# A change to a kernel

A Trainium2 kernel in raw Bass for eight cores. Each change is traced through the code before it is run; then its result is given, and at the end why.

## The inputs

From the reference program:

~~~python
D_MODEL = 1024
BATCH = 8
SEQ = 8192
DEPTH = 2
DEC_BATCH = 8
DEC_SEQ = 4096
PAST_LEN = 128
ATT_GROUPS = ((128, 1), (512, 4), (2048, 16))
ATT_HEADS = 8
ATT_HEAD_DIM = 64
ATT_GROUP_WIDTH = ATT_HEADS * ATT_HEAD_DIM
ATT_QKV_WIDTH = len(ATT_GROUPS) * 3 * ATT_GROUP_WIDTH
ROPE_DIM = ATT_HEAD_DIM // 4
ROPE_THETA = 500000.0
MLSTM_HEADS = 4
MLSTM_QK_DIM = D_MODEL // (2 * MLSTM_HEADS)
MLSTM_V_DIM = D_MODEL // MLSTM_HEADS
MLSTM_CHUNK = 128
MLSTM_IN_WIDTH = 2 * MLSTM_HEADS * MLSTM_QK_DIM + 2 * MLSTM_HEADS * MLSTM_V_DIM + 4 * MLSTM_HEADS
FFN_HIDDEN = int(math.ceil(8 * D_MODEL / 3 / 256)) * 256
N_MIXERS = 2
RMS_EPS = 1e-6
kernel_name = "hybrid_dilated_attn_mlstm_encoder"
def setup_inputs(seed: int = 0) -> dict:
    key = jax.random.key(seed)
    ks = iter(jax.random.split(key, 40))
    nrm = lambda shape, s=1.0: s * jax.random.normal(next(ks), shape, jnp.float32)
    dense = lambda fi, fo, s=1.0: nrm((fi, fo), s * fi ** -0.5)
    gain = lambda n: 1.0 + nrm((n,), 0.02)
    H = MLSTM_HEADS
    b_gates = jnp.concatenate([nrm((H,), 0.1), 3.0 + nrm((H,), 0.5), nrm((H,), 0.1), 3.0 + nrm((H,), 0.5)])
    return {
        "x_prompt": nrm((BATCH, SEQ, D_MODEL)),
        "x_sample": nrm((DEC_BATCH, DEC_SEQ, D_MODEL)),
        "c_prompt": nrm((BATCH, D_MODEL)),
        "c_sample": nrm((DEC_BATCH, D_MODEL)),
        "l0_ada_w": dense(D_MODEL, 6 * D_MODEL, 0.5),
        "l0_ada_b": nrm((6 * D_MODEL,), 0.02),
        "l0_norm1": gain(D_MODEL),
        "l0_attn_w_qkv": dense(D_MODEL, ATT_QKV_WIDTH),
        "l0_attn_w_o": dense(ATT_GROUP_WIDTH, D_MODEL),
        "l0_norm2": gain(D_MODEL),
        "l0_ffn_w_gu": dense(D_MODEL, 2 * FFN_HIDDEN),
        "l0_ffn_w_down": dense(FFN_HIDDEN, D_MODEL),
        "l1_ada_w": dense(D_MODEL, 6 * D_MODEL, 0.5),
        "l1_ada_b": nrm((6 * D_MODEL,), 0.02),
        "l1_norm1": gain(D_MODEL),
        "l1_mlstm_w_in": dense(D_MODEL, MLSTM_IN_WIDTH),
        "l1_mlstm_b_gates": b_gates,
        "l1_mlstm_head_norm": gain(MLSTM_HEADS * MLSTM_V_DIM),
        "l1_mlstm_w_out": dense(MLSTM_HEADS * MLSTM_V_DIM, D_MODEL),
        "l1_norm2": gain(D_MODEL),
        "l1_ffn_w_gu": dense(D_MODEL, 2 * FFN_HIDDEN),
        "l1_ffn_w_down": dense(FFN_HIDDEN, D_MODEL),
        "final_norm": gain(D_MODEL),
    }
~~~

## The kernel

This version passes the check below. Parts that the changes do not touch are left out, as marked.

~~~python
import numpy as np
from contextlib import ExitStack
import concourse.bass as bass
import concourse.mybir as mybir
from concourse.bass_utils import run_bass_kernel_spmd
F32 = mybir.dt.float32
BF16 = mybir.dt.bfloat16
AF = mybir.ActivationFunctionType
ALU = mybir.AluOpType
D = 1024
NK = 8
TT = 512
# ... lines 13 to 27 left out
class V:
    __slots__ = ("ap", "dep")
    def __init__(self, ap, dep):
        self.ap = ap
        self.dep = dep
# ... lines 33 to 41 left out
def _deps_of(xs):
    out = []
    for x in xs:
        if x is None or isinstance(x, (int, float)):
# ... lines 46 to 68 left out
class Prog:
    CE = ("pe", "act", "dve", "pool")
    ALLE = ("pe", "act", "dve", "pool", "sp")
    def __init__(self, nc):
# ... lines 73 to 75 left out
        self.cnt = {e: 0 for e in self.CE}
# ... lines 77 to 79 left out
        for q, n in (("sp", 28), ("pool", 20), ("act", 2)):
# ... lines 81 to 115 left out
    def blocker(self, rec):
        for d in rec.deps:
            mine = None
            for r, w in d.pend:
                if r is rec:
# ... lines 121 to 124 left out
            if mine is not None:
                return mine
        return None
    def emit(self, rec):
        if rec.done:
            return
        while True:
            b = self.blocker(rec)
            if b is None:
# ... lines 134 to 136 left out
        for d in rec.deps:
            d.pend = [x for x in d.pend if x[0] is not rec]
# ... lines 139 to 153 left out
    def run(self, threads):
# ... lines 155 to 157 left out
        live = [x for x in live if x[1] is not END]
        while live:
# ... lines 160 to 166 left out
            for r in q:
# ... lines 168 to 172 left out
                if self.blocker(r) is not None:
# ... lines 174 to 178 left out
                if best is None or t < bt:
                    best, bt = r, t
            if hit is not None:
# ... lines 182 to 184 left out
            for x in live:
# ... lines 186 to 199 left out
                if best is None or t < bt:
                    best, bt = x, t
            if step is None:
                if best is None:
# ... lines 204 to 207 left out
                assert best is not None, "nothing can go on"
# ... lines 209 to 213 left out
            if step[1] is END:
                live.remove(step)
    def _waits(self, eng, reads, writes, is_dma):
        need = {}
        def add(tok):
# ... lines 219 to 221 left out
        for d in reads:
            if d.w is not None:
                add(d.w)
        for d in writes:
            if d.w is not None and not (eng == "pe" and d.w[2] == "pe"):
                add(d.w)
            for k, (v_, e_) in d.r.items():
                if eng == "pe" and e_ == eng:
                    continue
                add((k, v_, e_))
# ... lines 232 to 264 left out
    def dma(self, q, out, in_, more=(), turn=False, after=(), gates=()):
        reads = [d for d in (in_.dep, *more) if not d.const]
        writes = [out.dep, *gates]
        dur = 0.55 if q == "pool" else 0.1
        after = list(after)
        self.later(q, lambda: self._dma(q, out, in_, reads, writes, dur, turn, after), reads, writes + after, dur)
# ... lines 271 to 308 left out
    def flush(self):
        nc = self.nc
        with nc.Block() as block:
            regs = {"pe": block.tensor, "act": block.scalar, "dve": block.vector,
                    "pool": block.gpsimd, "sp": block.sync}
            for e in self.ALLE:
# ... lines 315 to 318 left out
                def body(engine, ops=ops):
                    for waits, fn, sem, inc in ops:
                        for k, v_ in waits:
                            engine.wait_ge(k, v_)
                        if fn is not None:
                            fn(engine).then_inc(sem, inc)
                regs[e](body)
    def act(self, out, in_, func, bias=None, scale=None, accum_out=None):
        kw = {}
        if bias is not None:
            kw["bias"] = _ap(bias)
        if scale is not None:
            kw["scale"] = _ap(scale)
        if accum_out is not None:
            kw["accum_out"] = _ap(accum_out)
        o, i = out.ap, in_.ap
        self.op("act", lambda e: e.activation(out=o, in_=i, func=func, **kw),
                [in_, bias, scale], [out, accum_out],
                0.2 + 0.82e-3 * _n(in_) + (0.19 if accum_out is not None else 0))
    def tt(self, eng, out, in0, in1, op, also=()):
        o, a, b = out.ap, in0.ap, in1.ap
        self.op(eng, lambda e: e.tensor_tensor(out=o, in0=a, in1=b, op=op), [in0, in1] + list(also), [out],
                self.cost(eng, out, in0, in1))
# ... lines 342 to 347 left out
    def ts(self, eng, out, in0, s1, op0, s2=None, op1=None):
        o, a = out.ap, in0.ap
        s1a, s2a = _ap(s1), _ap(s2)
        if op1 is None:
# ... lines 352 to 392 left out
class Phase:
    def __init__(self, P, name):
        self.P = P
# ... lines 396 to 401 left out
    def sb(self, shape, dt):
        self.n += 1
        h = self.es.enter_context(self.nc.sbuf_tensor(f"{self.name}_s{self.n}", list(shape), dt))
        return Tile(h)
# ... lines 406 to 409 left out
    def __exit__(self, et, ev, tb):
        if et is None:
# ... lines 412 to 423 left out
    def sb(self, shape, dt):
        n = (2 if dt == F32 else 1)
        for k in shape[1:]:
            n *= k
        ap = self.h[0:shape[0], self.o:self.o + n]
        self.o += (n + 31) // 32 * 32
        assert self.o <= self.h.shape[1]
        if dt == F32:
            ap = ap.bitcast(F32)
        if len(shape) == 3:
            ap = ap.rearrange("p (a b) -> p a b", a=shape[1])
        return Tile(ap)
class Ring:
    def __init__(self, items):
        self.items = items
        self.i = 0
    def peek(self):
        return self.items[self.i % len(self.items)]
    def next(self):
        x = self.items[self.i % len(self.items)]
        self.i = (self.i + 1) % len(self.items)
        return x
def rws(r0, n, d):
    return slice(r0, r0 + d * (n - 1) + 1, d)
# ... lines 448 to 472 left out
def build(S0, S1):
    nc = bass.Bass("TRN2", target_bir_lowering=False)
    T = S0 + S1
    NT = T // TT
    NJ = T // 128
    SEG = ((0, S0), (S0, S1))
    def seg_of_row(r0):
        return 0 if r0 < S0 else 1
# ... lines 481 to 521 left out
    P = Prog(nc)
# ... lines 523 to 531 left out
    def load_w(ph, wd, ncols, nk=NK, c0=0, k0=0):
# ... lines 533 to 540 left out
    def load_row(t, l, s, which):
        for hf in range(2):
            P.dma("sp", t[:, hf * 512:(hf + 1) * 512],
                  V(MOD[l][s:s + 1, which * D + hf * 512: which * D + (hf + 1) * 512].to_broadcast([128, 512]),
                    dMOD[l][which * 2 + hf]))
    def load_vrow(t, idx):
        P.dma("sp", t[:], V(vrow_d[0:1, idx * D:(idx + 1) * D].to_broadcast([128, D]), dIN))
    class Ada:
# ... lines 549 to 554 left out
        def load(self, l, cb):
            aap, adep = self.aw.next()
            br, gr = self.br.next(), self.gr.next()
            which = cb // 4
            P.dma("sp", V(aap, adep), V(adaw_d[l][:, cb * 256:(cb + 1) * 256].rearrange("(k p) f -> p k f", p=128), dIN))
            o = 5 * D + 6 * D * l + cb * 256
            P.dma("sp", br[:], V(vrow_d[:, o:o + 256], dIN))
            if which in (1, 4):
                o = (2 * l + (which == 4)) * D + (cb % 4) * 256
                P.dma("sp", gr[:], V(vrow_d[:, o:o + 256], dIN))
            return aap, adep, br, gr
        def gen(self, l, cbs):
            nxt = self.load(l, cbs[0])
            for i, cb in enumerate(cbs):
# ... lines 569 to 577 left out
                P.tt("dve", mr[:], V(pap, pr), br[:], ALU.add)
                if cb // 4 in (1, 4):
                    P.stt(mr[:], mr[:], 1.0, gr[:], ALU.add, ALU.mult)
                P.dma("pool", V(MOD[l][:, cb * 256:(cb + 1) * 256], dMOD[l][cb // 2]), mr[:])
    class Norm:
        def __init__(self, ph, rstd, nx=3, nh=2, ntmp=2):
# ... lines 584 to 593 left out
        def stats(self, x):
# ... lines 595 to 600 left out
            else:
                P.ts("dve", ss[:, 0:1], ss[:, 0:1], 1.0 / D, ALU.mult, EPS, ALU.add)
                P.tt("pool", ss[:, 1:2], ss[:, 0:1], nhalf[:], ALU.pow)
            return tmp, ss
        def go(self, x, out, dep):
# ... lines 606 to 608 left out
            P.tt("dve", h[:], tmp[:], self.sh[:], ALU.add)
            P.dma("sp", V(out, dep), h[:], turn=True)
    class ResAdd:
        def __init__(self, ring):
            self.t_r = ring
        def go(self, x, ps, row):
            t = self.t_r.next()
            P.tt("dve", t[:], V(ps.h[:].rearrange("p b f -> p (b f)"), ps), row[:], ALU.mult)
            P.tt("dve", x[:], x[:], t[:], ALU.add)
# ... lines 618 to 624 left out
    def all_pieces():
        out = []
        for s, (soff, S) in enumerate(SEG):
            for b in range(S // BLK[s]):
# ... lines 629 to 636 left out
                ablk[s, b] = sum(x[5] for x in ps)
# ... lines 638 to 642 left out
    class A2:
        def __init__(self, ph, s_, o, pc, nb, npe=3):
# ... lines 645 to 656 left out
        def deps(self, g, r0, n, d):
            return dQ[g][r0 // 128:(r0 + d * (n - 1)) // 128 + 1]
        def issue_loads(self, pc):
# ... lines 660 to 667 left out
            P.dma("sp", qT[:, :, 0:nq * 128], V(QKV[g][rws(rq, 128 * nq, d), 0:512], dIN),
                  self.deps(g, rq, 128 * nq, d), turn=True)
            def kv(r, n, i, u, half):
                dep = self.deps(g, r, n, d)
                c = u * 128 + (64 if half == 1 else 0)
                P.dma("sp", V(kT.h[:, :, c:c + n], kT.deps[i]), V(QKV[g][rws(r, n, d), 512:1024], dIN), dep, turn=True)
                if half is None:
                    P.dma("sp", V(v.h[:, u:u + n // 128, :], v.deps[i]),
                          V(QKV[g][rws(r, n, d), 1024:1544].rearrange("(i p) c -> p i c", p=128), dIN), dep)
                else:
                    P.dma("sp", V(v.h[half * 64:half * 64 + 64, u, :], v.deps[i]), V(QKV[g][rws(r, n, d), 1024:1544], dIN), dep)
# ... lines 679 to 698 left out
        def prep(self, pieces, made, more):
            for i, pc in enumerate(pieces):
                yield lambda: self.npv >= i - self.nb + 1
                if made is not None:
# ... lines 703 to 749 left out
        def pv(self, pieces):
            for i, pc in enumerate(pieces):
# ... lines 752 to 758 left out
                for n in range(nq):
# ... lines 760 to 762 left out
                    for hv in range(2):
# ... lines 764 to 766 left out
                        for hh in range(4):
                            h = 4 * hv + hh
# ... lines 769 to 774 left out
                        P.copy("act", osb[:, hv, :], o[:, 0:260])
# ... lines 776 to 780 left out
                    self.free.add(two[0][2])
                    if n == nq - 1:
                        self.free.add(two[1][2])
# ... lines 784 to 796 left out
    with Phase(P, "a") as ph:
        P.dma("sp", cT[:], V(cT_d.rearrange("p (k s) -> p k s", s=2), dIN))
# ... lines 799 to 814 left out
        for _ in range(2):
# ... lines 816 to 829 left out
        def ld(t):
            x = nm.x_r.next()
            cs = cs_r.next()
            P.dma("sp", x[:], V(xin[t * 128:(t + 1) * 128, :], dIN))
            P.dma("sp", cs[:], V(rope_d[t * 128:(t + 1) * 128, :], dIN))
            xs[t] = (x, cs)
        cnt = {"prep": 0, "main": 0, "ada": 0}
        def prep():
            for t in range(NJ):
                yield lambda: cnt["main"] >= t - 1
# ... lines 840 to 850 left out
        def main():
            for t in range(NJ):
# ... lines 853 to 856 left out
                for g in range(3):
# ... lines 858 to 875 left out
                    for c, e, op in ((0, 8, ALU.subtract), (8, 0, ALU.add)):
# ... lines 877 to 885 left out
                cnt["main"] = t + 1
# ... lines 887 to 891 left out
        def prep_after():
            yield lambda: cnt["ada"] >= 1
            yield from prep()
        pieces = all_pieces()
        def attend():
            yield lambda: cnt["ada"] == 2 and cnt["main"] >= 4
            cnt["att"] = 1
            old = [t for _, t in awt]
            cv = Carve(pre)
            for k in range(4):
                t = cv.sb([128, D], BF16)
                P.dma("pool", t[:], V(wo_d[k * 128:(k + 1) * 128, :], dIN), after=old)
                wo_t.append(t)
            mem_gu(0, 0, cv)
            load_gu(0, 0, old)
        cnt["att"] = 0
        P.run([prep_after(), ada_all(), attend(),
               *a2.threads(pieces, lambda r: cnt["att"] and cnt["main"] > r // 128, lambda: cnt["main"] < NJ), main()])
        pieces = pieces[a2.n:]
    for v_ in dOG.values():
        v_.clear()
    def f1_phase(l, reg):
        fa = l == 0
        nkc = 4 if fa else 8
        XI = xin if fa else XB
        wdt = None
        with Phase(P, f"f1_{l}") as ph:
            wot = wo_t if fa else wout_t
            if fa:
                mems = [None, ph, ph, ph]
            else:
                cpre = Carve(pre)
                mems = [None, cpre, ph, ph]
            nm = Norm(ph, "pow", nx=2, nh=2, ntmp=1)
            for q in range(1, 4):
# ... lines 927 to 942 stand in the diff
                tord = list(range(NT))
            else:
                hng = cpre.sb([128, D], F32)
                P.dma("sp", hng[:], V(hn_d, dIN))
                P.ts("dve", hng[:], hng[:], 0.5, ALU.mult)
                og_r = Ring([[ph.sb([128, D], F32) for _ in range(2)] for _ in range(1)])
                s4_r = Ring([ph.sb([128, 8], F32) for _ in range(2)])
                chain = Chain(ph, Ring([ph.ps([128, 4, 128], F32)]), Ring([ph.ps([128, 1, 512], F32)]),
# ... lines 951 to 957 stand in the diff
            xs = {}
            yts = {}
            hx = {}
            ctx = {}
            gate = {}
            def ld(n):
                j = jord[n]
                og = og_r.next()
                r = slice(j * 128, (j + 1) * 128)
                more, gates = (), ()
                if fa:
                    b = blk_of(j * 128)
                    if b not in gate:
                        gate[b] = Dep()
                        more, gates = dOG[b], [gate[b]]
                    else:
                        more = [gate[b]]
                for t_, src in zip(og, OG if fa else (HF, SO)):
                    P.dma("sp", t_[:], V(src[r, :], dIN), more, gates=gates)
                    if gates:
                        more, gates = [gate[b]], ()
                xs[n] = og
            def mix_a(og, ytm, n):
                P.tt("dve", og[0][:], og[0][:], og[1][:], ALU.add)
                P.tt("dve", og[0][:], og[0][:], og[2][:], ALU.add)
                rd = rd_r.next()
                a3 = og[0].h[:].rearrange("p (h c) -> p h c", c=65)
                P.recip(V(rd.h[:].unsqueeze(2), rd), V(a3[:, :, 64:65], og[0]))
                P.tt("dve", V(ytm.h[:].rearrange("p (h c) -> p h c", c=64), ytm), V(a3[:, :, 0:64], og[0]),
                     V(bcast(rd.h[:], 64), rd), ALU.mult)
            def mix_b(og, ytm, n):
                hf, so = og
                s4 = s4_r.next()
                h4 = hf.h[:].rearrange("p (h c) -> p h c", h=4)
                if n >= HEAD:
                    P.tt("dve", V(h4, hf), V(h4, hf), chain.outs.pop(n)[:, :, 0:256], ALU.add)
                P.act(so[:], so[:], AF.Tanh, scale=0.5)
                for h in range(4):
                    P.act(ytm[:, h * 256:(h + 1) * 256], hf[:, h * 256:(h + 1) * 256], AF.Square, accum_out=s4[:, h:h + 1])
                P.stt(so[:], so[:], 1.0, hng[:], ALU.add, ALU.mult)
                P.ts("dve", s4[:, 0:4], s4[:, 0:4], 1.0 / 256, ALU.mult, EPS, ALU.add)
                P.tt("pool", s4[:, 4:8], s4[:, 0:4], V(nhalf.h[:].to_broadcast([128, 4]), nhalf), ALU.pow)
                for h in range(4):
                    hs_ = slice(h * 256, (h + 1) * 256)
# ... lines 1002 to 1009 stand in the diff
                    if fa:
                        yield lambda: ablk[blk_of(jord[n] * 128)] == 0
                    ld(n)
            def mixer():
                for n in range(NJ):
                    yield lambda: n in xs and (fa or n < HEAD or n in chain.outs) and cnt["r"] >= n - 1
                    og = xs.pop(n)
                    ytm = ytm_r.next()
                    yT = yT_r.next()
                    (mix_a if fa else mix_b)(og, ytm, n)
                    P.dma("sp", yT[:], ytm[:], turn=True)
                    yts[n] = yT
                    cnt["y"] = n + 1
            def front():
                for n in range(NJ):
                    j = jord[n]
                    yield lambda: n in yts and cnt["h"] >= n - 1
                    s = seg_of_row(j * 128)
                    if n == 0 or s != seg_of_row(jord[n - 1] * 128):
                        load_row(gt1, l, s, 2)
                    yT = yts.pop(n)
                    x = nm.x_r.next()
                    P.dma("sp", x[:], V(XI[j * 128:(j + 1) * 128, :], dIN))
                    for hf in range(2):
                        yield [yT] + wot, [pso_r]
                        pso = pso_r.next()
                        for c0 in range(0, nkc, 4):
                            if c0:
                                yield [yT] + wot, [pso]
                            P.mm([(pso.h[:], yT.h[:, c, :], wot[c].h[:, hf * 512:(hf + 1) * 512],
                                   c == 0, c == nkc - 1) for c in range(c0, c0 + 4)], [yT] + wot, [pso])
                        t = nm.tmp_r.next()
                        cols = slice(hf * 512, (hf + 1) * 512)
                        P.tt("dve", t[:, cols], pso[:], gt1[:, cols], ALU.mult)
                        P.tt("dve", x[:, cols], x[:, cols], t[:, cols], ALU.add)
# ... lines 1045 to 1047 left out
            def norm():
                for n in range(NJ):
                    j = jord[n]
                    tt, jj = j // 4, j % 4
                    yield lambda: cnt["r"] > n and cnt["main"] >= n // 4 - 1
# ... lines 1053 to 1057 left out
                    hT = ctx[tt]
                    nm.go(hx.pop(n), hT.h[:, :, jj * 128:(jj + 1) * 128], hT.deps[jj])
                    cnt["h"] = n + 1
            def unit(tt, jf):
                hT = ctx[tt]
                q = [b > jf for b in JQ].index(True) - 1
                c = (jf - JQ[q]) * 128
                wq_ = wgq[l][q]
                w = hT.deps + wq_
                pab = []
                easy = not fa or a2.npv >= a2.n
                sa = sa_r.next()
                for o in (0, 1):
                    yield w, [ab_r]
                    dst = ab_r.next()
                    pab.append(dst)
                    for k0 in (0, 4):
                        if k0:
                            yield w, [dst]
                        P.mm([(dst.h[:], wq_[k].h[:, o, c:c + 128], hT.h[:, k, :], k == 0, k == NK - 1)
                              for k in range(k0, k0 + 4)], w, [dst])
                    if o == 0:
                        if easy:
                            P.act(sa[:], dst[:], AF.Silu)
                        else:
                            P.act(sa[:], dst[:], AF.Tanh, scale=0.5)
                            P.stt(sa[:], sa[:], 1.0, dst[:], ALU.add, ALU.mult)
                mt = mt_r.next()
                if easy:
                    P.tt("dve", mt[:], sa[:], pab[1][:], ALU.mult)
                else:
                    P.stt(mt[:], sa[:], 0.5, pab[1][:], ALU.mult, ALU.mult)
                P.dma("pool", V(MT[jf * 128:(jf + 1) * 128, tt * TT:(tt + 1) * TT], Dep()), mt[:])
            def main():
                for i in range(0, NT):
# ... lines 1093 to 1099 stand in the diff
                                    cnt["main"] = e + 1
                    elif i > 1:
                        yield lambda: cnt["h"] >= 4 * i + 4
                        for jf in range(NJF):
                            yield from unit(tord[i], jf)
                        cnt["main"] = i + 1
            def down():
                yield lambda: a2.npv >= a2.n
                cv = Carve(reg)
                old = a2.all_deps()
                for k in range(NJF):
                    t = cv.sb([128, D], BF16)
                    P.dma("pool", t[:], V(wdn_d[l][k * 128:(k + 1) * 128, :], dIN), after=old)
                    wdt.append(t)
            def down_head():
                yield lambda: cnt["r"] == NJ
                cv = Carve(reg)
                for k in range(8):
                    t = cv.sb([128, D], BF16)
                    P.dma("pool", t[:], V(wdn_d[l][k * 128:(k + 1) * 128, :], dIN), after=wot)
                    wdt.append(t)
            cnt["r"] = 0
            wdt = []
            if fa:
                sides.append(down())
            else:
                sides.append(down_head())
            P.run([weights(), loader(), norm(), front(), mixer()] + sides + [main()])
        return wdt
    def f2_phase(l, last, extra=None, wdt=None, wnext=None):
        with Phase(P, f"f2_{l}") as ph:
            many = 1
            if len(wdt) < NJF:
                k0 = len(wdt)
                many = 3
                wdt = wdt + load_w(Carve(reg, k0 * D), wdn_d[l], D, nk=NJF - k0, k0=k0)
            mT_r = Ring([Parts(ph.sb([128, NJF, TT], BF16).h, 4) for _ in range(2)])
# ... lines 1137 to 1142 left out
            threads = [] if extra is None else [extra(ph, cnt)]
# ... lines 1144 to 1155 left out
            def ldm(tt):
                mT = mT_r.next()
                src = MT[:, tt * TT:(tt + 1) * TT].rearrange("(j p) t -> p j t", p=128)
                for q in range(4):
                    P.dma("sp", V(mT.h[:, JQ[q]:JQ[q + 1], :], mT.deps[q]), V(src[:, JQ[q]:JQ[q + 1], :], dIN))
                mts[tt] = mT
            ldm(0)
            def post(j, x):
# ... lines 1164 to 1166 left out
                P.ts("dve", ss[:, 0:1], ss[:, 0:1], 1.0 / D, ALU.mult, EPS, ALU.add)
                P.tt("pool", ss[:, 1:2], ss[:, 0:1], nhalf[:], ALU.pow)
                P.stt(o[:], x[:], ss[:, 1:2], gfin[:], ALU.mult, ALU.mult)
                r0 = j * 128
                dst = yp[r0:r0 + 128, :] if r0 < S0 else ys[r0 - S0:r0 - S0 + 128, :]
                P.dma("pool", V(dst, Dep()), o[:])
            def start(j):
# ... lines 1174 to 1179 left out
                P.dma("sp", x[:], V(XA[j * 128:(j + 1) * 128, :], dIN))
# ... lines 1181 to 1206 left out
            def main():
# ... lines 1208 to 1219 left out
                    for hf in range(2):
                        for q in range(4):
                            yield need(it, JQ[q], JQ[q + 1]), [it[2]]
                            part(it, hf, JQ[q], JQ[q + 1])
                    finish(it)
                    cnt["j"] = j + 1
            def other():
                yield lambda: cnt["j"] >= 8
                wnext()
            if wnext is not None:
                threads.append(other())
            if not last:
                threads.append(normer())
            P.run(threads + [main()])
    def ada1(ph, cnt):
        aw = [ph.sb([128, 8, 256], F32) for _ in range(2)]
        ada = Ada(ph, [(t.h[:], t) for t in aw], [ph.ps([128, 512], F32)])
        def g():
            yield from ada.gen(1, list(range(8)))
            cnt["ada"] = 1
            yield from ada.gen(1, list(range(8, 24)))
        return g()
    class Held:
        def __init__(self, q, k, v, kT, gd, deps):
            self.q, self.k, self.v, self.kT, self.gd = q, k, v, kT, gd
            self.qd, self.kd, self.vd, self.kTd, self.gdd = deps
        def g(self, c0, c1):
            return V(self.gd[:, c0:c1], self.gdd)
    class Chain:
        def __init__(self, ph, s_, u_, c_, hp):
            self.hp = hp
            self.chat = [ph.sb([128, 257], F32) for _ in range(4)]
            self.cbf = [ph.sb([128, 257], BF16) for _ in range(4)]
            self.at_r = Ring([ph.sb([128, 4, 128], BF16) for _ in range(2)])
            self.u_r = Ring([ph.sb([128, 4, 257], F32) for _ in range(2)])
# ... lines 1255 to 1261 stand in the diff
            self.qT_r = Ring([ph.sb([128, 4, 128], BF16) for _ in range(nb)])
            self.k_r = Ring([ph.sb([128, 512], BF16) for _ in range(nb)])
# ... lines 1264 to 1270 stand in the diff
                    if out:
                        P.dma("pool", d, buf[:])
                    else:
                        P.dma("sp", buf[:], d)
        def threads(self, jobs, loads=None, skip=0, stop=None):
            self.ns = self.nu = skip
            self.held = {}
            self.ats = {}
            ch = []
            for dr, s in jobs:
                soff, S = SEG[s]
                order = list(range(S // 128)) if dr == 0 else list(range(S // 128 - 1, -1, -1))
                ch += [(dr, i == 0, soff + j * 128) for i, j in enumerate(order)]
            self.skip, self.prev = skip, None
            ch = ch[:stop]
            return [self.cell(ch), self.score(ch)] + ([self.loader(ch)] if loads else [])
        def load(self, n, c):
            dr, first, r0 = c
            qT, k, v, gd, kT = self.qT_r.next(), self.k_r.next(), self.v_r.next(), self.gd_r.next(), self.kT_r.next()
            P.dma("sp", qT[:], V(QT1[:, r0:r0 + 128].rearrange("(h p) t -> p h t", p=128), dQT[r0 // TT]))
            P.dma("sp", kT[:], V(KV1[r0:r0 + 128, 0:512], dKV[r0 // 128]), turn=True)
            P.dma("sp", k[:], V(KV1[r0:r0 + 128, 0:512], dKV[r0 // 128]))
            P.dma("sp", v[:], V(KV1[r0:r0 + 128, 512:1540], dKV[r0 // 128]))
            P.dma("sp", gd[:], V(GD[r0:r0 + 128, :], dGQ[r0 // TT]))
            self.held[n] = Held(qT.h[:], k.h[:], v.h[:], kT.h[:], gd.h[:], (qT, k, v, kT, gd))
        def loader(self, ch):
            nb = len(self.k_r.items)
            if self.skip:
                dr, first, r0 = ch[self.skip - 1]
                gd = self.gd_r.next()
                P.dma("sp", gd[:], V(GD[r0:r0 + 128, :], dGQ[r0 // TT]))
                self.prev = Held(None, None, None, None, gd.h[:], (None, None, None, None, gd))
            for n, c in enumerate(ch):
                if n < self.skip:
                    continue
# ... lines 1306 to 1322 left out
        def cell(self, ch):
            hp = self.hp
            prev = None
            for n, c in enumerate(ch):
                if n < self.skip:
                    continue
                dr, first, r0 = c
# ... lines 1330 to 1336 left out
                at = self.ats.pop(n)
                x = self.held.pop(n)
                us = self.u_r.next()
                rr = self.rr_r.next()
                for p_ in range(4 // hp):
                    rd = [at, x.vd, x.qd] + self.cbf[hp * p_:hp * p_ + hp]
                    yield [x.kd, x.vd], [self.c_]
                    pc = self.c_.next()
                    P.mm([(pc.h[:, b, 0:257], x.k[:, (hp * p_ + b) * 128:(hp * p_ + b + 1) * 128],
                           x.v[:, (hp * p_ + b) * 257:(hp * p_ + b + 1) * 257], True, True) for b in range(hp)],
                         [x.kd, x.vd], [pc])
                    for b in range(hp):
                        h = hp * p_ + b
                        ch_ = self.chat[h]
                        if prev is None:
                            P.copy("dve", ch_[:], pc[:, b, 0:257])
                        else:
                            P.stt(ch_[:], ch_[:], prev.g(8 + dr * 4 + h, 9 + dr * 4 + h), pc[:, b, 0:257], ALU.mult, ALU.add)
                    yield rd, [self.u_]
                    pu = self.u_.next()
                    items = []
                    for b in range(hp):
                        h = hp * p_ + b
                        va = x.v[:, h * 257:(h + 1) * 257]
                        items.append((pu.h[:, b, 0:257], at.h[:, h, :], va, True, False))
                        items.append((pu.h[:, b, 0:257], x.q[:, h, :], self.cbf[h].h[:], False, True))
                    P.mm(items, rd, [pu])
                    P.copy("act", us[:, hp * p_:hp * p_ + hp, :], pu[:, :, 0:257])
                    for b in range(hp):
                        h = hp * p_ + b
                        P.act(self.cbf[h][:], self.chat[h][:], AF.Copy, scale=x.g(8 + dr * 4 + h, 9 + dr * 4 + h))
                P.act(V(rr.h[:, 0:4].unsqueeze(2), rr), us[:, :, 256:257], AF.Abs)
                P.tt("dve", rr[:, 0:4], rr[:, 0:4], x.g(dr * 4, dr * 4 + 4), ALU.max)
                P.recip(rr[:, 4:8], rr[:, 0:4])
                P.tt("pool", us[:, :, 0:256], us[:, :, 0:256], V(bcast(rr.h[:, 4:8], 256), rr), ALU.mult)
# ... lines 1372 to 1381 stand in the diff
                self.nu = n + 1
    HEAD = 8
    dKV = [Dep() for _ in range(NJ)]
    dGQ = [Dep() for _ in range(NT)]
    dQT = [Dep() for _ in range(NT)]
    dHF = [Dep() for _ in range(NJ)]
    reg = G.sb([128, NJF * D], BF16)
    with Phase(P, "b") as ph:
        wdt0 = f1_phase(0, reg)
        cpre = Carve(pre)
        wi = [cpre.sb([128, 3088], BF16) for _ in range(5)] + [ph.sb([128, 3088], BF16) for _ in range(3)]
        def load_wi():
            for k in range(NK):
                P.dma("pool", wi[k][:], V(win_d[k * 128:(k + 1) * 128, :], dIN))
        f2_phase(0, False, ada1, wdt0, load_wi)
        uneg = ph.sb([128, 384], F32)
        P.dma("pool", uneg[:], V(uneg_d, dIN))
        hT_r = Ring([ph.sb([128, 4, NK, 128], BF16) for _ in range(2)])
        q_r = Ring([ph.sb([128, 4, TT], BF16) for _ in range(2)])
        NB = 4
        kv_r = Ring([Parts(ph.sb([128, 2052], BF16).h, 3) for _ in range(NB)])
        kT_r = Ring([ph.sb([128, 4, 128], BF16) for _ in range(NB)])
        so_r = Ring([ph.sb([128, D], F32) for _ in range(2)])
        gt_r = Ring([ph.sb([128, 4, 16], F32) for _ in range(2)])
        ll_r = Ring([ph.sb([128, 4, 8], F32) for _ in range(2)])
        a_r = Ring([ph.sb([128, 4, 8], F32) for _ in range(2)])
        ea_r = Ring([ph.sb([128, 4, 8], F32) for _ in range(2)])
        pb_r = Ring([ph.sb([128, 64], F32) for _ in range(2)])
        gd_r = Ring([ph.sb([128, 4, 16], F32) for _ in range(3)])
        mmr = Ring([ph.ps([128, 512], F32) for _ in range(3)])
        s_r = Ring([ph.ps([128, 4, 128], F32)])
        u_r = Ring([ph.ps([128, 2, 512], F32)])
        c_r = Ring([ph.ps([128, 2, 512], F32)])
        for kv in kv_r.items:
            P.memset("pool", V(kv.h[:, 1024:2052].rearrange("p (h c) -> p h c", c=257)[:, :, 256:257], kv.deps[2]), 1.0)
        ctx = {}
        KS = float(128 ** -0.5)
        cnt = {"main": 0}
# ... lines 1420 to 1426 stand in the diff
                yield lambda: cnt["main"] >= tt - 1
                hT = hT_r.next()
                for jj in range(0, 4, 2):
                    P.dma("sp", hT[:, jj:jj + 2], V(HT[4 * tt + jj:4 * tt + jj + 2].rearrange("j p (k t) -> p j k t", k=NK), dIN))
                ctx[tt] = hT
        def main():
            for tt in range(NT):
                yield lambda: tt in ctx and ch.nu >= 4 * tt - 6
                hT = ctx.pop(tt)
                gt, ll, aa, ea, gd = gt_r.next(), ll_r.next(), a_r.next(), ea_r.next(), gd_r.next()
                yield [hT] + wi, [mmr]
                gp = mmr.next()
                gpv = gp.h[:, 0:64].rearrange("p (j c) -> p j c", j=4)
                for j in range(4):
                    P.mm([(gpv[:, j, :], hT.h[:, j, k, :], wi[k].h[:, 3072:3088], k == 0, k == NK - 1)
                          for k in range(NK)], [hT] + wi, [gp])
                P.tt("dve", gt[:], V(gpv, gp), V(bgt.h[:].unsqueeze(1).to_broadcast([128, 4, 16]), bgt), ALU.add)
                g4 = gt.h[:].rearrange("p j (d k h) -> p (j d) k h", d=2, k=2)
                l3 = ll.h[:].rearrange("p j (d h) -> p (j d) h", d=2)
                P.act(V(l3, ll), V(g4[:, :, 1, :], gt), AF.Exp, scale=-1.0)
                P.act(ll[:], ll[:], AF.Ln, bias=1.0)
                def mm8(lhs, rhs):
                    yield [hT] + wi, [mmr]
                    t = mmr.next()
                    P.mm([(t.h[:], lhs(k), rhs(k), k == 0, False) for k in range(4)], [hT] + wi, [t])
                    yield [hT] + wi, [t]
                    P.mm([(t.h[:], lhs(k), rhs(k), False, k == NK - 1) for k in range(4, 8)], [hT] + wi, [t])
                    return t
                qs = q_r.next()
                for c in range(4):
                    pf = yield from mm8(lambda k: wi[k].h[:, c * 128:(c + 1) * 128], lambda k: hT.h[:, :, k, :])
                    P.copy("act", qs[:, c, :], pf[:])
                P.dma("pool", V(QT1[:, tt * TT:(tt + 1) * TT].rearrange("(h p) t -> p h t", p=128), dQT[tt]), qs[:])
                yield [ll, uneg], [mmr]
                pb = mmr.next()
# ... lines 1462 to 1475 left out
                P.dma("pool", V(GD[tt * TT:(tt + 1) * TT, :].rearrange("(j p) c -> p j c", p=128), dGQ[tt]), gd[:])
                for j in range(4):
                    r0 = tt * TT + j * 128
                    n = tt * 4 + j
                    yield lambda: ch.nu >= n - NB + 1
                    kv = kv_r.next()
                    kT = kT_r.next()
                    pk = yield from mm8(lambda k: hT.h[:, j, k, :], lambda k: wi[k].h[:, 512:1024])
                    for dd in range(2):
                        P.stt(V(kv.h[:, dd * 512:(dd + 1) * 512].rearrange("p (h c) -> p h c", h=4), kv.deps[dd]),
                              V(pk.h[:].rearrange("p (h c) -> p h c", h=4), pk), KS,
                              V(bcast(ea.h[:, j, dd * 4:dd * 4 + 4], 128), ea), ALU.mult, ALU.mult)
                        if dd == 0:
                            P.dma("sp", kT[:], V(kv.h[:, 0:512], kv.deps[0]), turn=True)
                    for b in range(2):
                        pv = yield from mm8(lambda k: hT.h[:, j, k, :], lambda k: wi[k].h[:, 1024 + b * 512:1536 + b * 512])
                        P.copy("dve", V(kv.h[:, 1024 + b * 514:1024 + (b + 1) * 514].rearrange("p (h c) -> p h c", c=257)[:, :, 0:256], kv.deps[2]),
                               V(pv.h[:].rearrange("p (h c) -> p h c", c=256), pv))
                    P.dma("pool", V(KV1[r0:r0 + 128, :], dKV[r0 // 128]), V(kv.h[:, 512:2052], kv.deps[1]), [kv.deps[2]])
                    ch.held[n] = Held(qs.h[:, :, j * 128:(j + 1) * 128], kv.h[:, 0:512], kv.h[:, 1024:2052], kT.h[:], gd.h[:, j, :],
                                      (qs, kv.deps[0], kv.deps[2], kT, gd))
                    so = so_r.next()
                    for b in range(2):
                        po = yield from mm8(lambda k: hT.h[:, j, k, :], lambda k: wi[k].h[:, 2048 + b * 512:2560 + b * 512])
                        P.copy("act", so[:, b * 512:(b + 1) * 512], po[:])
                    P.dma("pool", V(SO[r0:r0 + 128, :], Dep()), so[:])
                cnt["main"] = tt + 1
        def guw():
            yield lambda: cnt["main"] >= NT - 8
            cv = Carve(reg)
            for k in range(8):
                t = cv.sb([128, D], BF16)
                P.dma("pool", t[:], V(wout_d[k * 128:(k + 1) * 128, :], dIN))
                wout_t.append(t)
            mem_gu(1, 0, Carve(reg, 10240))
# ... lines 1511 to 1517 stand in the diff
    P.barrier()
    P.flush()
    return nc, P
_CACHE = {}
def make_in_maps(inp, S0, S1, cores):
    c = host_consts()
    rope = np.concatenate([rope_table(S0), rope_table(S1)], axis=0)
    def colmajor(v):
        return np.ascontiguousarray(np.asarray(v, np.float32).reshape(-1, 128).T)
    vrow = np.concatenate([np.asarray(inp[n], np.float32) for n in
                           ("l0_norm1", "l0_norm2", "l1_norm1", "l1_norm2", "final_norm", "l0_ada_b", "l1_ada_b")])
    vrow = np.ascontiguousarray(np.broadcast_to(vrow[None, :], (2, vrow.shape[0])))
    bg = np.ascontiguousarray(np.broadcast_to(np.asarray(inp["l1_mlstm_b_gates"], np.float32)[None, :], (128, 16)))
    hn = np.ascontiguousarray(np.broadcast_to(np.asarray(inp["l1_mlstm_head_norm"], np.float32)[None, :], (128, D)))
    shared = {
        "rope": rope, "vrow": vrow, "bgates": bg, "hnorm": hn,
        "ident": c["ident"], "amask": c["amask"], "m01": c["m01"], "uneg": c["uneg"],
        "adaw0": np.asarray(inp["l0_ada_w"], np.float32), "adaw1": np.asarray(inp["l1_ada_w"], np.float32),
        "wqkv": np.asarray(inp["l0_attn_w_qkv"], np.float32), "wo": np.asarray(inp["l0_attn_w_o"], np.float32),
        "wgu0": np.asarray(inp["l0_ffn_w_gu"], np.float32), "wgu1": np.asarray(inp["l1_ffn_w_gu"], np.float32),
        "wdn0": np.asarray(inp["l0_ffn_w_down"], np.float32), "wdn1": np.asarray(inp["l1_ffn_w_down"], np.float32),
        "win": np.asarray(inp["l1_mlstm_w_in"], np.float32), "wout": np.asarray(inp["l1_mlstm_w_out"], np.float32),
    }
    maps = []
    for i in cores:
        xp = np.asarray(inp["x_prompt"][i], np.float32)[:S0]
        xs = np.asarray(inp["x_sample"][i], np.float32)[:S1]
        cp = np.asarray(inp["c_prompt"][i], np.float32)
        cs = np.asarray(inp["c_sample"][i], np.float32)
        cT = np.stack([colmajor(cp), colmajor(cs)], axis=2).reshape(128, 16)
        m = dict(shared)
        m["xin"] = np.ascontiguousarray(np.concatenate([xp, xs], axis=0))
        m["cT"] = np.ascontiguousarray(cT)
        maps.append(m)
    return maps
# ... lines 1553 to 1563 left out
~~~

## The check

Each version is built for the chip and then run in the instruction-level simulator with its race detector on. The run must end, and the outputs must be finite and agree with the reference within bounds. A version can fail by a data race, a semaphore race, a deadlock, NaN or inf, wrong values, a read of memory that it has not written, or a refusal by the build. The simulator fills memory that was never written with NaN and refuses most reads of bytes that still belong to an earlier tile. The race detector takes semaphore waits and drains, with what follows from them, as order. Queue order serves between TensorE's matmuls and transposes, except in the row-tile case below; on another engine it does not order a compute instruction's write after an earlier compute instruction's read, whatever the distance. It also counts as data races, when nothing orders them, two engines on one PSUM bank and 32-partition quadrant, reads included; two matmuls from different row tiles of one tiling mode into one bank and quadrant; and two Pool instructions in which different Q7 cores both read or both write the same 16 partitions, the cores being counted from each operand's start partition. A wait on an engine's compute instruction covers its earlier compute instructions. Most reads of SBUF or PSUM bytes last written under another tensor's name are refused, padding included.

## Change 1, to the kernel above

~~~diff
--- before.py
+++ after.py
@@ -927,16 +927,16 @@
                 mem_gu(l, q, mems[q])
             gt1 = (ph if fa else cpre).sb([128, D], F32)
             hT_r = Ring([Parts(ph.sb([128, NK, TT], BF16).h, 4) for _ in range(2)])
-            sa_r = Ring([ph.sb([128, TT], F32)])
-            mt_r = Ring([ph.sb([128, TT], BF16) for _ in range(2 if fa else 3)])
+            sa_r = Ring([ph.sb([128, TT], F32) for _ in range(2 if fa else 1)])
+            mt_r = Ring([ph.sb([128, TT], BF16) for _ in range(3)])
             two = (ph, ph if fa else Carve(reg, 8 * D))
             yT_r = Ring([m.sb([128, nkc, 128], BF16) for m in two])
             ytm_r = Ring([m.sb([128, nkc * 128], BF16) for m in two])
             ab_r = Ring([ph.ps([128, TT], F32) for _ in range(4)])
             pso_r = Ring([ph.ps([128, 512], F32)])
-            cnt = {"y": 0, "h": 0, "main": 0}
+            cnt = {"y": 0, "h": 0, "main": 0, "w": 0}
             if fa:
-                og_r = Ring([[ph.sb([128, 520], F32) for _ in range(3)] for _ in range(2)])
+                og_r = Ring([[ph.sb([128, 520], F32) for _ in range(3)] for _ in range(1)])
                 rd_r = Ring([ph.sb([128, 8], F32) for _ in range(2)])
                 a2 = A2(Carve(reg), [ph.ps([128, 2, 512], F32)], [ph.ps([128, 512], F32)], 2, 2, 2)
                 sides = a2.threads(split(pieces, 2), lambda r: cnt["h"] >= 4, lambda: True)
@@ -951,7 +951,7 @@
                               Ring([ph.ps([128, 1, 512], F32)]), 1)
                 chain.rings(ph, 3)
                 chain.room = lambda n: cnt["y"] >= n - 1
-                chain.save(False)
+                chain.spill(False)
                 sides = chain.threads([(1, 0), (1, 1)], True, HEAD)
                 tord = list(range(S0 // TT - 1, -1, -1)) + list(range(NT - 1, S0 // TT - 1, -1))
             jord = [tt * 4 + jj for tt in tord for jj in (range(4) if fa else range(3, -1, -1))]
@@ -1002,8 +1002,9 @@
                     P.stt(ytm[:, hs_], hf[:, hs_], s4[:, 4 + h:5 + h], so[:, hs_], ALU.mult, ALU.mult)
             def weights():
                 for q in range(1, 4):
-                    yield lambda: cnt["h"] >= 2 + 2 * q
+                    yield lambda: cnt["h"] >= min(3 + 2 * q, 8)
                     load_gu(l, q)
+                    cnt["w"] = q
             def loader():
                 for n in range(NJ):
                     yield lambda: cnt["y"] >= n - len(og_r.items) + 1
@@ -1093,7 +1094,7 @@
                     if i == 0:
                         for q in range(4):
                             for e in range(2):
-                                yield lambda: cnt["h"] >= 4 * e + 4
+                                yield lambda: cnt["h"] >= 4 * e + 4 and cnt["w"] >= q
                                 for jf in range(JQ[q], JQ[q + 1]):
                                     yield from unit(tord[e], jf)
                                 if q == 3:
@@ -1255,7 +1256,7 @@
             self.rr_r = Ring([ph.sb([128, 8], F32) for _ in range(2)])
             self.s_, self.u_, self.c_ = s_, u_, c_
             self.outs = {}
-            self.sum = None
+            self.total = None
             self.room = lambda n: True
             self.begin = lambda: True
         def rings(self, ph, nb):
@@ -1264,7 +1265,7 @@
             self.v_r = Ring([ph.sb([128, 1028], BF16) for _ in range(nb)])
             self.gd_r = Ring([ph.sb([128, 16], F32) for _ in range(nb + 1)])
             self.kT_r = Ring([ph.sb([128, 4, 128], BF16) for _ in range(nb)])
-        def save(self, out):
+        def spill(self, out):
             for h in range(4):
                 for buf, st in ((self.chat[h], ST), (self.cbf[h], SB)):
                     d = V(st[:, h * 257:(h + 1) * 257], Dep())
@@ -1372,10 +1373,10 @@
                 hv = HF[r0:r0 + 128, :].rearrange("p (h c) -> p h c", h=4)
                 if dr == 0:
                     P.dma("pool", V(hv, dHF[r0 // 128]), us[:, :, 0:256])
-                elif self.sum is not None:
-                    P.dma("sp", self.sum[:], V(hv, dHF[r0 // 128]))
-                    P.tt("dve", self.sum[:], self.sum[:], us[:, :, 0:256], ALU.add)
-                    P.dma("pool", V(hv, dHF[r0 // 128]), self.sum[:])
+                elif self.total is not None:
+                    P.dma("sp", self.total[:], V(hv, dHF[r0 // 128]))
+                    P.tt("dve", self.total[:], self.total[:], us[:, :, 0:256], ALU.add)
+                    P.dma("pool", V(hv, dHF[r0 // 128]), self.total[:])
                 else:
                     self.outs[n] = us
                 prev = x
@@ -1420,7 +1421,7 @@
         ch = Chain(ph, s_r, u_r, c_r, 2)
         cb = Chain(ph, s_r, u_r, c_r, 2)
         cb.rings(ph, 2)
-        cb.sum = ph.sb([128, 4, 256], F32)
+        cb.total = ph.sb([128, 4, 256], F32)
         cb.begin = lambda: cnt["main"] >= S0 // TT + 1 and ch.nu >= S0 // 128
         def prep():
             for tt in range(NT):
@@ -1511,7 +1512,7 @@
             load_gu(1, 0)
         def tail():
             yield lambda: cb.nu >= HEAD
-            cb.save(True)
+            cb.spill(True)
         P.run([*ch.threads([(0, 0), (0, 1)]), *cb.threads([(1, 0)], True, 0, HEAD), prep(), main(), guw(), tail()])
     wdt1 = f1_phase(1, reg)
     f2_phase(1, True, None, wdt1)
~~~

### Trace

1. The diff, in order.
 - `sa_r`: two `[128, TT]` F32 slots if `fa`, else one (it was one for both). `mt_r`: three BF16 slots for both (it was two if `fa`, else three).
 - `cnt` in `f1_phase` gains the key `"w"`, starting at 0.
 - `og_r` for `fa`: one set of three `[128, 520]` F32 tiles instead of two sets.
 - `chain.save(False)` becomes `chain.spill(False)`.
 - `weights()`: the threshold goes from `2 + 2 * q` to `min(3 + 2 * q, 8)`, and `cnt["w"] = q` follows each `load_gu(l, q)`.
 - `main()` with `i == 0`: the condition gains `cnt["w"] >= q`.
 - `Chain`: `self.sum` becomes `self.total`, method `save` becomes `spill`, with the uses in `cell`, in phase b and in `tail`.
 - No PSUM ring, semaphore count or DRAM index is altered.

2. Space in `f1_0`. `sa_r` grows by 512 * 4 = 2048 bytes per partition and `mt_r` by 512 * 2 = 1024. `og_r` loses one set, 3 * 520 * 4 = 6240. The net is 3168 bytes less. In `f1_1` there is one `sa` slot and three `mt` slots, as before, so the net is 0. The phase shrinks or stays equal, and the question of space closes. PSUM in `f1_0` stays `ab_r` 4 banks, `pso_r` 1, A2 2 + 1, which is 8.

3. One `og` set: can the loader and mixer block each other? The loader yields `cnt["y"] >= n - len(og_r.items) + 1`, which is `cnt["y"] >= n` with one item. Trip n=0: 0 >= 0, `ld(0)` puts `xs[0]`. Mixer n=0: `n in xs` and `cnt["r"] >= -1`; it runs `mix_a` and sets `cnt["y"] = 1`. Trip n=1: the loader needs y >= 1, which holds; the mixer needs r >= 0. Trip n=2: the loader needs y >= 2, the mixer needs r >= 1, which `front` gives after tile 0; `front` needs `cnt["h"] >= n - 1`, which is -1 for n=0. At n=NJ-1 the loader needs y >= NJ-1, set by mixer NJ-2. Each of these counts waits only on a lower tile or on an earlier stage of the same tile. The threshold is derived from the ring length, so it follows the change.

4. Is the single `og` set overwritten while still read? The readers of set n are the two adds, `P.recip` and the last `P.tt` of `mix_a`, all on DVE, and all are handed to `P` before `cnt["y"] = n + 1`. The next `P.dma("sp", t_[:], ...)` has `writes = [out.dep, *gates]`. `_waits` runs `for d in writes: if d.w is not None ... add(d.w)` and then adds every entry of `d.r`. For `og[0]` that covers the DVE write by the adds and the DVE reads by `recip` and the multiply; for `og[1]` and `og[2]` it covers the DVE reads. The skip is only for `eng == "pe"`. The load therefore waits for DVE, and the old two-set distance carried no order. Closed by that loop.

5. The gate chain in `ld`. For the first tile of block b the first of the three DMAs carries `more, gates = dOG[b], [gate[b]]`, and the other two take `[gate[b]]` as a read. Later tiles read `gate[b]` alone. This does not depend on which `og` set is used. The loader also waits for `ablk[...] == 0`. Could attention now wait on the loader? The side threads start on `cnt["h"] >= 4`, reached with tiles 0 to 3: front n=3 needs h >= 2, norm n=3 needs r > 3 and main >= -1. Those trips ask nothing new of attention, so the slower loader adds no edge to the cycle.

6. `sa_r` with two slots. `unit` takes `sa = sa_r.next()` once. ScalarE writes it (`AF.Silu` or `AF.Tanh`), DVE reads it into `mt`. In unit u and unit u+2 the same slot meets again, and the ScalarE write finds the DVE read in `d.r`. In the non-easy branch `P.stt(sa[:], sa[:], 1.0, dst[:], ...)` is DVE in place, with the ScalarE write as `d.w` of a read. Every slot is written in full before its first read, as `sa[:]` is the whole tile. The operands stay one PSUM tensor and one SBUF tensor, with F32 `sa`. Closed.

7. `mt_r` with three slots. DVE writes `mt[:]`, a pool DMA reads it into a distinct `MT` slice. Slot 0 recurs at unit 3, where the DVE write waits on the DMA's token in `d.r`. Closed by the same `_waits` loop.

8. The thresholds of `weights()`. q=1: min(5, 8) = 5. q=2: min(7, 8) = 7. q=3: min(9, 8) = 8. Can h reach 8 before any trip of `main` completes? Norm n=7 needs `cnt["main"] >= 7//4 - 1` = 0, which holds. Norm n=8 needs main >= 1, so h stops at 8 until `main` has done q=3, e=0. Without the `min`, q=3 would ask for 9 and meet a cycle: h held at 8, w held at 2, main waiting for w >= 3. With the cap at 8 the wait is met.

9. The new wait in `main`. q=0, e=0: h >= 4 and w >= 0. q=0, e=1: h >= 8 and w >= 0. q=1, e=0: w >= 1, which needs h >= 5, already passed. q=2: w >= 2, h >= 7, passed. q=3: w >= 3, h >= 8, reached. Then `cnt["main"] = 1` at e=0 lets norm 8 on. For i > 1 there is no w test, but w is 3 by then. The lambda reads `q` and `e` while the generator is suspended, so it sees the current values.

10. Does h reach 8 independently of w? Norm 7 needs r > 7. `front`, `mixer` and `loader` do not read w or any `wgq` tile. In `f1_1`, tiles below HEAD = 8 need no `chain.outs`: `fa or n < HEAD or n in chain.outs`. In `f1_0`, tiles 4 to 7 need `ablk` at 0, as tiles 0 to 3 of the same block already did; the attention of `f1_0` is gated by h >= 4 and not by w. The hT ring has two slots, and tiles 0 to 7 are `tord[0]` and `tord[1]`. No cycle.

11. Order of weight load against matmul. `load_gu(l, q)` hands its DMAs to `P` before `cnt["w"] = q`, and the unit's `w = hT.deps + wq_` is read by `P.mm` afterwards. The read thus comes after the write in trace order and waits on its token. The old code relied on thread timing; the new wait makes this firmer. The body of `load_gu` is left out, but it is called the same way. The later load only delays the first write into memory whose readers all follow.

12. The renames. `spill` is defined once and called by `chain.spill(False)` and `cb.spill(True)`. `self.total = None` is set in `__init__`, then `cb.total = ph.sb(...)` in phase b, before `P.run`. `cell` tests and uses `self.total` in four places. For `ch`, dr is 0 throughout; for `chain` total is None and `self.outs[n] = us` is taken. The printed lines keep no `.sum` or `.save`. The left-out lines of `loader` and `cell` are untouched by the diff. The memory, DMAs and order are identical.

13. Weighing. No size grows beyond what was freed, each ring's reuse goes through `_waits`, and the counters have a solution on every trip. The riskiest new access is the DMA into the single `og` set right after `mix_a`, closed by the `d.r` loop over `writes`. The riskiest wait is `cnt["w"] >= 3`, closed by `min(3 + 2 * q, 8)`. The forecast is a pass.

Verdict before the run: it passes the check (chance of passing: 94 in 100).

### Result

The version passed the check. It also gave the right result on a Trainium2 chip.

## Why change 1 passed

A near version read memory that it had not written, or went out of bounds:

~~~text
RuntimeError: Attempt to read data for sbuf tensor f1_0_s28 (id: 109) accessed memory that's potentially conflicting with
  - a_s47 (line 404, 
~~~

From that version to this one (the hunks that bear on the fault; 6 others are left out):

~~~diff
--- before.py
+++ after.py
@@ -935,5 +935,5 @@
             ab_r = Ring([ph.ps([128, TT], F32) for _ in range(4)])
             pso_r = Ring([ph.ps([128, 512], F32)])
-            cnt = {"y": 0, "h": 0, "main": 0}
+            cnt = {"y": 0, "h": 0, "main": 0, "w": 0}
             if fa:
                 og_r = Ring([[ph.sb([128, 520], F32) for _ in range(3)] for _ in range(1)])
@@ -1003,6 +1003,7 @@
             def weights():
                 for q in range(1, 4):
-                    yield lambda: cnt["h"] >= 3 * q
+                    yield lambda: cnt["h"] >= min(3 + 2 * q, 8)
                     load_gu(l, q)
+                    cnt["w"] = q
             def loader():
                 for n in range(NJ):
@@ -1094,5 +1095,5 @@
                         for q in range(4):
                             for e in range(2):
-                                yield lambda: cnt["h"] >= 4 * e + 4
+                                yield lambda: cnt["h"] >= 4 * e + 4 and cnt["w"] >= q
                                 for jf in range(JQ[q], JQ[q + 1]):
                                     yield from unit(tord[e], jf)
~~~

The easiest place to break is the hand-over of the gate/up weights to `unit`. `norm()` waits on `cnt["main"] >= n // 4 - 1`, so `cnt["h"]` stops at 8 until `main` has run the q=3, e=0 units and set `cnt["main"] = 1`. All weight loads must therefore be issued by h = 8. `min(3 + 2 * q, 8)` gives 5, 7 and 8. `cnt["w"] = q` follows `load_gu(l, q)`, and `cnt["w"] >= q` keeps the units of q behind it. `_waits` can order a read only after a write already handed to `P`.

The near version asked `3 * q`: 3, 6 and 9. Nine is out of reach before the q=3, e=0 units, and its `main` had no test on `w`. Those matmuls were handed over with no earlier weight write to wait on. The message says that `f1_0_s28` was read while its bytes conflicted with `a_s47` of phase a. That `f1_0_s28` is a q=3 weight tile is likely; the message does not say so. The kernel before the change used `2 + 2 * q`, at most 8, which protected it without the counter. The deciding rule comes from the code and the message.

Reuse of the single `og` set is held by the `d.r` loop in `_waits`.

The trace in hindsight. The forecast was right. Step 8 decided it, with 9 and 11: h is held at 8, the cap lets the q=3 load be issued, and the counter puts it before the matmuls. Step 8's cycle "without the `min`" is sound for a version with the `w` test, not run; without that test the near run shows an early read instead. Step 11 rests on the left-out body of `load_gu`, and steps 5 and 10 on left-out attention lines. The passing result settles the single `og` set, the counter waits and the renames for this build.

To carry over. When a threshold for a load thread changes in such a thread-scheduled builder, compute the highest value the counter can reach before the first consumer, and check that the consumer waits for the load to have been issued, since `_waits` sees only writes already handed over.
